# A change to a kernel

A Trainium2 kernel in raw Bass. Each change is traced through the code before it is run; then its result is given, and at the end why.

## The inputs

From the reference program:

~~~python
D_MODEL = 1024
BATCH = 1
SEQ = 256
DEPTH = 2
N_META = 16
GRID_W = 64
NORM_EPS = 1e-6
SC_WIDTH = D_MODEL // 2
SC_KERNEL = 3
GLA_HEADS = 4
GLA_DV = (D_MODEL // 2) // GLA_HEADS
GLA_DK = GLA_DV // 2
GLA_GATE_RANK = 16
GLA_GATE_TAU = 16.0
GLA_CHUNK = 64
MIX_SPLIT_SIZES = [SC_WIDTH] * 3 + [GLA_HEADS * GLA_DK] * 2 + [GLA_HEADS * GLA_DV] * 2 + [GLA_GATE_RANK] * 2
MIX_IN = sum(MIX_SPLIT_SIZES)
ATT_HEAD_DIM = 64
ATT_HEADS = D_MODEL // ATT_HEAD_DIM
ATT_KV_HEADS = 4
ATT_GROUP = ATT_HEADS // ATT_KV_HEADS
ATT_BLOCK = 128
ROPE_THETA = 10000.0
ATT_IN = ATT_HEADS * ATT_HEAD_DIM + 2 * ATT_KV_HEADS * ATT_HEAD_DIM
MOE_GROUPS = 4
MOE_EXPERTS_PER_GROUP = 8
N_EXPERTS = MOE_GROUPS * MOE_EXPERTS_PER_GROUP
MOE_TOP_K = 2
MOE_D_FF = 256
N_EVEN = (DEPTH + 1) // 2
N_ODD = DEPTH // 2
kernel_name = "hybrid_conv_gla_axialgqa_hmoe_encoder"
_drawn_inputs = setup_inputs
def setup_inputs(seed: int = 0) -> dict:
    key = jax.random.key(seed)
    ks = jax.random.split(key, 24)
    nrm = lambda k, shape, scale: jax.random.normal(k, shape, jnp.float32) * scale
    gain = lambda k, shape: 1.0 + 0.02 * jax.random.normal(k, shape, jnp.float32)
    D = D_MODEL
    return {
        "x": nrm(ks[0], (BATCH, SEQ, D), 1.0),
        "meta_tokens": nrm(ks[1], (N_META, D), 1.0),
        "norm_mix": gain(ks[2], (DEPTH, D)),
        "norm_ffn": gain(ks[3], (DEPTH, D)),
        "norm_final": gain(ks[4], (D,)),
        "sc_w_in": nrm(ks[5], (N_EVEN, D, MIX_IN), D ** -0.5),
        "sc_conv_w": nrm(ks[6], (N_EVEN, SC_KERNEL, SC_WIDTH), SC_KERNEL ** -0.5),
        "gla_w_gate_fwd": nrm(ks[7], (N_EVEN, GLA_GATE_RANK, GLA_HEADS * GLA_DK), GLA_GATE_RANK ** -0.5),
        "gla_b_gate_fwd": nrm(ks[8], (N_EVEN, GLA_HEADS * GLA_DK), 0.1),
        "gla_w_gate_bwd": nrm(ks[9], (N_EVEN, GLA_GATE_RANK, GLA_HEADS * GLA_DK), GLA_GATE_RANK ** -0.5),
        "gla_b_gate_bwd": nrm(ks[10], (N_EVEN, GLA_HEADS * GLA_DK), 0.1),
        "gla_norm_w": gain(ks[11], (N_EVEN, GLA_DV)),
        "sc_w_out": nrm(ks[12], (N_EVEN, SC_WIDTH + GLA_HEADS * GLA_DV, D), (SC_WIDTH + GLA_HEADS * GLA_DV) ** -0.5),
        "att_w_in": nrm(ks[13], (N_ODD, D, ATT_IN), D ** -0.5),
        "att_q_norm": gain(ks[14], (N_ODD, ATT_HEAD_DIM)),
        "att_k_norm": gain(ks[15], (N_ODD, ATT_HEAD_DIM)),
        "att_w_out": nrm(ks[16], (N_ODD, ATT_HEADS * ATT_HEAD_DIM, D), (ATT_HEADS * ATT_HEAD_DIM) ** -0.5),
        "moe_w_group": nrm(ks[17], (DEPTH, D, MOE_GROUPS), D ** -0.5),
        "moe_b_group": nrm(ks[18], (DEPTH, MOE_GROUPS), 0.01),
        "moe_w_expert": nrm(ks[19], (DEPTH, D, N_EXPERTS), D ** -0.5),
        "moe_b_expert": nrm(ks[20], (DEPTH, N_EXPERTS), 0.01),
        "moe_w_gate": nrm(ks[21], (DEPTH, N_EXPERTS, D, MOE_D_FF), D ** -0.5),
        "moe_w_up": nrm(ks[22], (DEPTH, N_EXPERTS, D, MOE_D_FF), D ** -0.5),
        "moe_w_down": nrm(ks[23], (DEPTH, N_EXPERTS, MOE_D_FF, D), MOE_D_FF ** -0.5),
    }
def setup_inputs(seed=0):
    import zlib
    import numpy as np
    out = dict(_drawn_inputs(seed))
    spreads = {}
    factors = {'norm_final': 2.876,
     'att_q_norm': 5.905,
     'att_k_norm': 8.0,
     'moe_b_group': 3.386,
     'moe_b_expert': 4.371}
    for name, (base, spread) in spreads.items():
        noise = np.random.default_rng([zlib.crc32(name.encode()), seed]).standard_normal(out[name].shape)
        drawn = base * np.exp(spread * noise) if base else spread * noise
        out[name] = __import__('jax').numpy.asarray(drawn.astype(out[name].dtype))
    for name, factor in factors.items():
        out[name] = (out[name] * factor).astype(out[name].dtype)
    return out
~~~

## The kernel

This version passes the check below. Parts that the changes do not touch are left out, as marked.

~~~python
import concourse.bass as bass
from concourse import mybir
from contextlib import ExitStack
def build_program(nc: bass.Bass, A: dict, out: bass.AP):
    f32 = mybir.dt.float32
    f32r = mybir.dt.float32r
    u32 = mybir.dt.uint32
    i32 = mybir.dt.int32
    ALU = mybir.AluOpType
    ACT = mybir.ActivationFunctionType
    X = mybir.AxisListType.X
    P = 128
    SEQ, D = A["x"].shape[1], A["x"].shape[2]
    NM = A["meta_tokens"].shape[0]
    T = NM + SEQ
    KC = D // P
    TILE_AT = [0, NM, NM + P]
# ... lines 18 to 24 left out
    W = 512
# ... lines 26 to 30 left out
    UNIT = 2048
    RING = 16
    NSPLIT = [len(MIX0_COLS), len(MIX1_COLS)]
    MIX_RING = 8
# ... lines 35 to 52 left out
    with ctx:
        def sb(name, shape, dt=f32):
            return ctx.enter_context(nc.sbuf_tensor(name, shape, dt))
        made = {}
        def sem(name):
            if name not in made:
                made[name] = ctx.enter_context(nc.semaphore(name))
            return made[name]
# ... lines 61 to 63 left out
        with ExitStack() as plain:
            ring = plain.enter_context(nc.sbuf_tensor("ring", [P, RING * UNIT], f32))
            hnT = plain.enter_context(nc.sbuf_tensor("hnT", [P, KC, T], f32))
        slots = [ring[:, i * UNIT:(i + 1) * UNIT] for i in range(RING)]
        mix_lo = [sb(f"mix_lo{i}", [P, UNIT], f32r) for i in range(MIX_RING)]
        scratch = sb("scratch", [P, SCRATCH])
# ... lines 70 to 73 left out
        hnT_hi = sb("hnT_hi", [P, KC, T], f32r)
# ... lines 75 to 85 left out
        gain_att = sb("gain_att", [P, KC])
# ... lines 87 to 95 left out
        hnT_lo = turns.enter_context(nc.sbuf_tensor("hnT_lo", [P, KC, T], f32r))
# ... lines 97 to 102 left out
        def carve(*shape):
            n = 1
            for s in shape:
                n *= s
            ap = area[0][:, spent[0]:spent[0] + n]
            spent[0] += n
            assert spent[0] <= area[0].shape[1], spent[0]
            if len(shape) == 2:
                return ap.rearrange("p (a b) -> p a b", a=shape[0])
            if len(shape) == 3:
                return ap.rearrange("p (a b c) -> p a b c", a=shape[0], b=shape[1])
            return ap
# ... lines 115 to 120 left out
        before = consts[:, 640:768]
# ... lines 122 to 126 left out
        wgate = carve(1, W)[0:2 * RANK + 1, 0, :]
# ... lines 128 to 130 left out
        la = carve(3, W)
# ... lines 132 to 134 left out
        kend = carve(3, W)
# ... lines 136 to 141 left out
        la_tmp = scratch[:, spent[0] - 48 - 2048 - 2048 - 3 * W - 8 * T:][:, 0:3 * W].rearrange("p (a b) -> p a b", a=3)
        yb = kend
        v = hn[:, 0:3, 0:W]
        rs = hn[:, 0:3, W:2 * W]
# ... lines 146 to 148 left out
        vs = carve(3, KVH * HD)
        vm = carve(2, KVH * HD)
        rope_a = carve(QH // 2, HD)
        rope_b = carve(QH // 2, HD)
# ... lines 153 to 159 stand in the diff
        kT1 = carve(KVH, T)
        probs = carve(8, T)
        parts = probs[:, 4:6, :].rearrange("p a b -> p (a b)")[:, 0:W]
        pT = carve(4, 4 * P)
# ... lines 164 to 167 left out
        xT = hnT[:, :, 0:2 * P]
# ... lines 169 to 173 left out
        y = carve(2, W)
# ... lines 175 to 189 left out
        B = [ctx.enter_context(nc.psum_tensor(f"bank{i}", [P, W], f32)) for i in range(8)]
# ... lines 191 to 205 left out
        PROJ, total = {}, 0
        for kind, count in (("g", 1), ("q", 2), ("k", 2), ("v", 4), ("r", 3), ("ax", 4), ("ac", 4), ("ab", 4),
                            ("out0", 6), ("kv", 3), ("q1", 2), ("q2", 2), ("out1", 4)):
            PROJ[kind] = total
# ... lines 210 to 216 stand in the diff
            n = mix_unit(l, 0, 0) + u
            mine = n in MIX_POOL
            return ("mix_lo_pool" if mine else "mix_lo_dve"), sum((i in MIX_POOL) == mine for i in range(n + 1))
        def low_mix(eng, ops, l, u):
            n = mix_unit(l, 0, 0) + u
            slot = u % MIX_RING
            eng.wait_ge(sem("mix_hi"), n + 1)
            ops.tensor_tensor(mix_lo[slot][:, :], slots[slot], mix_buf(u)[:, :].bitcast(f32), ALU.subtract)\
               .then_inc(sem(mix_low_done(l, u)[0]), 1)
        def wait_mix_read(eng, l, b):
            kind, count = MIX_READ[l][b]
            eng.wait_ge(sem("proj_ps"), PROJ[kind] + count)
# ... lines 229 to 235 left out
        SUM_BANK = [2, 3, 4, 5, 2, 3, 4, 5]
# ... lines 237 to 243 left out
        def _(sp):
            sp.dma_start(h[:, 1, :], A["x"][0, 0:P, :]).then_inc(sem("h_in"), 16)
            sp.dma_start(h[:, 2, :], A["x"][0, P:2 * P, :]).then_inc(sem("h_in"), 16)
            sp.dma_start(h[0:NM, 0, :], A["meta_tokens"]).then_inc(sem("h_in"), 16)
            sp.dma_start(gain[:, :], A["norm_mix"][0:1, :].broadcast_to([P, D])).then_inc(sem("gain0_in"), 16)
            sp.dma_start(consts[:, 0:P], A["consts"][:, 0:P]).then_inc(sem("ident_in"), 16)
            def mix_block(l, b, half):
                slot = (2 * b + half) % MIX_RING
                dst = slots[slot].rearrange("p (c n) -> p c n", c=4)
                w_in, w_out = (A["sc_w_in"], A["sc_w_out"]) if l == 0 else (A["att_w_in"], A["att_w_out"])
                cols = MIX0_COLS if l == 0 else MIX1_COLS
                if b < len(cols):
                    src = w_in[0].rearrange("(p c) n -> p c n", c=KC)[:, :, cols[b]:cols[b] + W]
                else:
                    n = b - len(cols)
                    src = w_out[0].rearrange("(c p) n -> p c n", c=KC)[:, :, n * W:(n + 1) * W]
                sp.dma_start(dst, src[:, 4 * half:4 * half + 4, :]).then_inc(sem(f"mix_w{slot}"), 16)
# ... lines 261 to 271 left out
            def first_units0():
                sp.wait_ge(sem("proj_ps"), PROJ["ac"] + 4)
                unit(0, 0)
                unit(0, 1)
                sp.wait_ge(sem("proj_ps"), PROJ["ab"] + 4)
# ... lines 277 to 300 left out
            for b in range(NMIX[0]):
                if b == 2:
                    sp.dma_start(consts[:, P:], A["consts"][:, P:]).then_inc(sem("consts_in"), 16)
                if 2 * b >= MIX_RING:
                    wait_mix_read(sp, 0, b - MIX_RING // 2)
# ... lines 306 to 325 left out
            for b in range(NMIX[1]):
                if 2 * b < MIX_RING:
                    sp.wait_ge(sem("stage_done0"), more0 * NSTAGE + stage_of(NU - RING + 2 * b + 1) + 1)
                else:
                    wait_mix_read(sp, 1, b - MIX_RING // 2)
# ... lines 331 to 339 left out
        def _(pool):
            pool.memset(wgate[:, :], 0.0).then_inc(sem("pool_step"), 1)
            pool.wait_ge(sem("pool_step"), 1)
            pool.memset(gT[2 * RANK:2 * RANK + 1, :], 1.0).then_inc(sem("pool_step"), 1)
            pool.wait_ge(sem("pool_step"), 2)
            pool.dma_start(w_g_in, A["sc_w_in"][0].rearrange("(p c) n -> p c n", c=KC)[:, :, 6 * W:6 * W + 2 * RANK])\
# ... lines 346 to 354 left out
            for u in range(2, 2 * NSPLIT[0], 2):
                low_mix(pool, nc.gpsimd, 0, u)
            pool.dma_start(qk_gain[:, 0, :], A["att_q_norm"].broadcast_to([P, HD])).then_inc(sem("att_params_in"), 16)
            pool.dma_start(qk_gain[:, 1, :], A["att_k_norm"].broadcast_to([P, HD])).then_inc(sem("att_params_in"), 16)
            pool.dma_start(gain_att[:, :], A["norm_mix"][1].rearrange("(p c) -> p c", c=KC)).then_inc(sem("att_params_in"), 16)
# ... lines 360 to 364 left out
                pool.dma_start(b_route[:, l, 0:G], A["moe_b_group"][l:l + 1, :].broadcast_to([P, G])).then_inc(sem("route_in"), 16)
                pool.dma_start(b_route[:, l, G:36], A["moe_b_expert"][l:l + 1, :].broadcast_to([P, 32])).then_inc(sem("route_in"), 16)
            for n in (1, 3, 4):
                src = {1: A["norm_ffn"][0:1, :], 3: A["norm_ffn"][1:2, :], 4: A["norm_final"].rearrange("(a n) -> a n", a=1)}[n]
# ... lines 369 to 379 stand in the diff
            tiles = len(NORM_TILES[n - 1]) if n else 3
            if n == 0:
                eng.wait_ge(sem("h_in"), 48)
            elif n in (1, 3):
# ... lines 384 to 390 left out
        def _(act):
            link = chain(act, "act_chain")
            def norm(n, steps=None):
# ... lines 394 to 401 left out
                def turned(i, t):
                    m = TILE_N[t]
                    act.wait_ge(sem("hnT_ps"), 2 * (HN_BEFORE[n] + i) + 1)
                    nc.scalar.activation(hnT[:, 0:4, TILE_AT[t]:TILE_AT[t] + m], turn_place(n, i, 0), ACT.Copy).then_inc(sem("hnT_act"), 1)
# ... lines 406 to 429 left out
            def transposes_out(n):
                for i, t in enumerate(NORM_TILES[n]):
                    m = TILE_N[t]
                    for half in range(2):
                        act.wait_ge(sem("hnT_ps"), 2 * (HN_BEFORE[n] + i) + half + 1)
                        nc.scalar.activation(hnT_hi[:, 4 * half:4 * half + 4, TILE_AT[t]:TILE_AT[t] + m],
                                             B[half][:, :].rearrange("p (c n) -> p c n", c=4)[:, :, 0:m], ACT.Copy).then_inc(sem("hnT_act"), 1)
            def round_mix(l, b, half):
                u = 2 * b + half
                at = [x % MIX_RING for x in range(2 * NMIX[0])] if l else []
                at += [x % MIX_RING for x in range(u + 1)]
                act.wait_ge(sem(f"mix_w{at[-1]}"), 16 * at.count(at[-1]))
                if u >= MIX_BUFS:
                    b0, half0 = (u - MIX_BUFS) // 2, (u - MIX_BUFS) % 2
                    if half0 == 0:
                        act.wait_ge(sem("mix_used"), l * NSPLIT[0] + b0 + 1)
                    else:
                        wait_mix_read(act, l, b0)
                nc.scalar.activation(mix_buf(u)[:, :], slots[at[-1]], ACT.Copy).then_inc(sem("mix_hi"), 1)
# ... lines 449 to 453 left out
            act.wait_ge(sem("pool_step"), 2)
            act.wait_ge(sem("proj_ps"), PROJ["g"] + 1)
            nc.scalar.activation(gT[0:2 * RANK, :], B[2][0:2 * RANK, 0:T], ACT.Copy).then_inc(sem("g_ev"), 1)
            def q_out(m):
                act.wait_ge(sem("proj_ps"), PROJ["q"] + m + 1)
                nc.scalar.activation(qT[:, m, :], B[3 + m][:, 0:T], ACT.Copy, scale=DK ** -0.5).then_inc(sem("q_ev"), 1)
# ... lines 460 to 464 left out
            for t in range(3):
                n = TILE_N[t]
                act.wait_ge(sem("la_act"), t + 1)
                nc.scalar.activation(la_tmp[0:n, t, :], la_tmp[0:n, t, :], ACT.Exp, scale=-1.0).then_inc(sem("la_act"), 1)
# ... lines 469 to 474 left out
            def vT_out(m):
                act.wait_ge(sem("proj_ps"), PROJ["v"] + m + 1)
                nc.scalar.activation(vT[:, m, :], B[[7, 3, 4, 5][m]][:, 0:T], ACT.Copy).then_inc(sem("vT_ev"), 1)
# ... lines 478 to 483 left out
            for dm in range(4):
# ... lines 485 to 487 left out
                nc.scalar.activation(Ei[:, dm, :], B[LA_BANK[dm]][:, 0:T], ACT.Exp, scale=-1.0).then_inc(sem("E_exp"), 1)
# ... lines 489 to 493 left out
            def gate_out(t):
                n = TILE_N[t]
                act.wait_ge(sem("proj_ps"), PROJ["r"] + t + 1)
# ... lines 497 to 501 left out
            def ax_out(m):
                act.wait_ge(sem("proj_ps"), PROJ["ax"] + m + 1)
                act.wait_ge(sem("clear"), 2)
                nc.scalar.activation(z[:, m, 1:T + 1], B[2 + m % 2][:, 0:T], ACT.Copy).then_inc(sem("ax_ev"), 1)
# ... lines 506 to 525 left out
            round_mix(0, 5, 1)
            act.wait_ge(sem("proj_ps"), PROJ["ab"] + 4)
            for i, t in enumerate((1, 2, 0)):
                n = TILE_N[t]
                act.wait_ge(sem("ybT_ps"), i + 1)
                nc.scalar.activation(hnT[:, 4:8, TILE_AT[t]:TILE_AT[t] + n],
                                     B[OUT_BANK[i]][:, :].rearrange("p (c n) -> p c n", c=4)[:, :, 0:n], ACT.Copy).then_inc(sem("ybT_ev"), 1)
            for half in range(2):
                act.wait_ge(sem("proj_ps"), PROJ["out0"] + 3 + half)
                nc.scalar.activation(y[:, half, :], B[[0, 3][half]][:, :], ACT.Copy).then_inc(sem("parts"), 1)
            def moe(l):
# ... lines 537 to 541 left out
                nc.scalar.activation(logitsT[64:100, TILE_AT[a]:T], B[6][64:100, TILE_AT[a]:T], ACT.Copy).then_inc(sem("logitsT2"), 1)
# ... lines 543 to 546 left out
                def x_out(base, p):
                    for k in (0, 2):
                        act.wait_ge(sem(f"x_ps{l}"), 2 * base + 4 * p + k + 1)
                        nc.scalar.activation(xT[:, 2 * k:2 * k + 2, :], B[0][:, :].rearrange("p (c n) -> p c n", c=2), ACT.Copy).then_inc(sem(f"x_act{l}"), 1)
                def one_round(base):
                    x_out(base, 0)
                    for q in range(NQ):
# ... lines 554 to 556 left out
                        nc.scalar.activation(heT[:, :, :], B[3][:, 0:2 * P].rearrange("p (c n) -> p c n", c=2), ACT.Copy).then_inc(sem(f"heT{l}"), 1)
# ... lines 558 to 560 left out
                        nc.scalar.activation(y[:, 0, :], B[5][:, :], ACT.Copy).then_inc(sem(f"y_act{l}"), 1)
                one_round(0)
                act.wait_ge(sem("rounds_known"), l + 1)
                more = act.value_load(more_rounds[0:1, l:l + 1], min_val=0, max_val=ROUNDS - 1)
                with act.If(more > 0):
                    with act.Fori(0, more) as r:
# ... lines 567 to 586 stand in the diff
            def q_squares(n, i):
                act.wait_ge(sem("proj_ps"), PROJ[("q1", "q2")[n]] + i + 1)
                if n or i:
                    act.wait_ge(sem("head_var"), 3 + 2 * n + i)
                qb = B[[0, 1, 4, 6][2 * n + i]][:, :].rearrange("p (h d) -> p h d", h=8)
# ... lines 592 to 594 left out
            def k_squares(nth, t):
                n = TILE_N[t]
                bank = B[[2, 5, 7][t]]
                if nth > 1:
                    act.wait_ge(sem("head_var"), nth - 1)
                nc.scalar.activation(ksq[0:n, :, :], bank[0:n, 0:256].rearrange("p (h d) -> p h d", h=KVH), ACT.Square).then_inc(sem("k_sq"), 1)
                if t:
                    nc.scalar.activation(vs[:, t, :], bank[:, 256:512], ACT.Copy, scale=stats[:, 2, 3, t:t + 1]).then_inc(sem("kv_raw"), 1)
                else:
                    act.wait_ge(sem("pool_step"), 4)
# ... lines 605 to 619 stand in the diff
            q_squares(1, 1)
            act.wait_ge(sem("kT_ps"), 2 + 1)
            nc.scalar.activation(kT1[:, 0:2, NM:T], B[2][:, :].rearrange("p (a n) -> p a n", a=2), ACT.Copy).then_inc(sem("kT1_ev"), 1)
            act.wait_ge(sem("kT_ps"), 2 + 3)
            nc.scalar.activation(kT1[:, :, 0:NM], B[5][:, 0:KVH * NM].rearrange("p (a n) -> p a n", a=KVH), ACT.Copy).then_inc(sem("kT1_ev"), 1)
            def qT_out(n):
                act.wait_ge(sem("qT_ps"), 2 * n + 1)
                nc.scalar.activation(qT1[:, 4 * n:4 * n + 4, 0:P], B[[0, 4][n]][:, :].rearrange("p (c n) -> p c n", c=4), ACT.Copy).then_inc(sem("qT_act"), 1)
            qT_out(0)
            def exps(p):
                for i in range(2):
                    for o in range(2):
# ... lines 632 to 637 left out
                        nc.scalar.activation(probs[:, 4 * (p % 2) + 2 * i + o, :], B[2 * i + o][:, 0:T], ACT.Exp,
                                             bias=att_max[:, k:k + 1], scale=hstat[:, 3, at:at + 1],
                                             accum_out=att_sum[:, k:k + 1]).then_inc(sem("p_exp"), 1)
            def pT_out(p):
                if p >= 2:
                    act.wait_ge(sem("oT_ps"), p - 1)
                for o in range(2):
                    act.wait_ge(sem("pT_ps"), 3 * p + o + 1)
                    nc.scalar.activation(pT[:, 2 * (p % 2) + o, :], B[4 + o][:, :], ACT.Copy).then_inc(sem("pT_ev"), 1)
            def oT_out(p):
                act.wait_ge(sem("oT_ps"), p + 1)
                nc.scalar.activation(hnT[:, p, 0:2 * P], B[7][:, 0:2 * P], ACT.Copy).then_inc(sem("oT_ev"), 1)
# ... lines 650 to 661 left out
        def _(dve):
# ... lines 663 to 674 left out
            def scale_tile(n, i, inverted=False):
# ... lines 676 to 683 left out
                nc.vector.scalar_tensor_tensor(hn[0:m, t, :], h[0:m, t, :], stats[0:m, n, 3, t:t + 1], gain[0:m, :],
                                               ALU.mult, ALU.mult).then_inc(sem("hn_ready"), 1)
# ... lines 686 to 695 left out
            def transposes_out(n):
                for i, t in enumerate(NORM_TILES[n]):
                    m = TILE_N[t]
                    for half in range(2):
                        part = slice(4 * half, 4 * half + 4)
                        dve.wait_ge(sem("hnT_act"), hnT_count(n) + 2 * i + half + 1)
                        nc.vector.tensor_tensor(hnT_lo[:, part, TILE_AT[t]:TILE_AT[t] + m],
                                                B[half][:, :].rearrange("p (c n) -> p c n", c=4)[:, :, 0:m],
                                                hnT_hi[:, part, TILE_AT[t]:TILE_AT[t] + m].bitcast(f32), ALU.subtract).then_inc(sem("hnT_dve"), 1)
            def turned(n, i):
# ... lines 706 to 708 left out
                nc.vector.tensor_copy(hnT[:, 4:8, TILE_AT[t]:TILE_AT[t] + m], turn_place(n, i, 1)).then_inc(sem("hnT_dve"), 1)
# ... lines 710 to 715 left out
            nc.vector.tensor_tensor(w_g_lo[:, :, :], w_g_in, w_g_hi[:, :, :].bitcast(f32), ALU.subtract).then_inc(sem("clear"), 1)
# ... lines 717 to 720 left out
            for m in range(2):
                dve.wait_ge(sem("proj_ps"), PROJ["k"] + m + 1)
                nc.vector.tensor_copy(kT[:, m, :], B[5 + m][:, 0:T]).then_inc(sem("kT_ev"), 1)
            for t in range(3):
# ... lines 725 to 727 left out
                nc.vector.scalar_tensor_tensor(la[0:n, t, :], la_tmp[0:n, t, :], -1.0 / TAU, la[0:n, t, :], ALU.mult, ALU.add).then_inc(sem("la_ready"), 1)
# ... lines 729 to 731 left out
            nc.vector.tensor_copy(ktok[0:NM, 0, :], B[7][0:NM, 0:256]).then_inc(sem("k_ev"), 1)
# ... lines 733 to 738 left out
            for t in range(3):
                n = TILE_N[t]
                dve.wait_ge(sem("kend_exp"), t + 1)
                for d in range(2):
                    ke = kend[0:n, t, 256 * d:256 * d + 256]
                    nc.vector.tensor_tensor(ke, ke, ktok[0:n, t, :], ALU.mult).then_inc(sem("kend"), 1)
# ... lines 745 to 749 left out
            def update_state(k):
# ... lines 751 to 758 left out
                for m in range(2):
                    nc.vector.scalar_tensor_tensor(state[:, 4 * d + i, m, :], state[:, 4 * d + i - 1, m, :], decay[:, 2 * d + m, j:j + 1], got[:, m, :],
                                                   ALU.mult, ALU.add).then_inc(sem("state"), 1)
            def gate_scaled(t):
# ... lines 763 to 765 left out
                nc.vector.tensor_tensor(r4, r4, gla_gain[0:n, :].unsqueeze(1).to_broadcast([n, HEADS, DV]), ALU.mult).then_inc(sem("rs_ready"), 1)
# ... lines 767 to 770 left out
            for d in range(2):
                nc.vector.tensor_tensor(E[:, 2 * d:2 * d + 2, :], E[:, 2 * d:2 * d + 2, :], qT[:, :, :], ALU.mult).then_inc(sem("qk_dec"), 1)
                nc.vector.tensor_tensor(Ei[:, 2 * d:2 * d + 2, :], Ei[:, 2 * d:2 * d + 2, :], kT[:, :, :], ALU.mult).then_inc(sem("qk_dec"), 1)
# ... lines 774 to 780 left out
            def mask_scores(i, t):
                n = TILE_N[t]
                for hd in range(HEADS):
# ... lines 784 to 786 left out
                    nc.vector.tensor_tensor(masked[0:n, HEADS * (i % 2) + hd, :].rearrange("p (d c) -> p d c", d=2)[:, :, 0:n],
                                            score_place(i, hd)[0:n, :].rearrange("p (d c) -> p d c", d=2)[:, :, 0:n],
                                            fwd_bwd[0:n, :].rearrange("p (d c) -> p d c", d=2)[:, :, 0:n], ALU.mult).then_inc(sem("masked"), 1)
            def head_norm(i, t):
                n = TILE_N[t]
                dve.wait_ge(sem("o_ss"), 4 * i + 4)
                nc.vector.tensor_scalar(oss[0:n, i, 1, :], oss[0:n, i, 0, :], 1.0 / DV, EPS, ALU.mult, ALU.add).then_inc(sem("o_var"), 1)
# ... lines 794 to 796 left out
                for hd in range(HEADS):
                    src = B[OUT_BANK[i] + hd % 2][0:n, (hd // 2) * DV:(hd // 2 + 1) * DV]
                    nc.vector.scalar_tensor_tensor(yb[0:n, t, hd * DV:(hd + 1) * DV], src, oss[0:n, i, 3, hd:hd + 1],
                                                   rs[0:n, t, hd * DV:(hd + 1) * DV], ALU.mult, ALU.mult).then_inc(sem("yb_ready"), 1)
            def conv_input(m):
                dve.wait_ge(sem("proj_ps"), PROJ["ac"] + m + 1)
                dve.wait_ge(sem("ax_ev"), m + 1)
                zz = z[:, m, 1:T + 1]
                nc.vector.tensor_tensor(zz, B[2 + m % 2][:, 0:T], zz, ALU.mult).then_inc(sem("z_ready"), 1)
# ... lines 806 to 828 left out
            dve.wait_ge(sem("proj_ps"), PROJ["ab"] + 4)
            for m in range(4):
                nc.vector.tensor_tensor(hnT[:, m, :], B[YA_BANK[m]][:, 0:T], conv[:, m, :], ALU.mult).then_inc(sem("ya_ready"), 1)
# ... lines 832 to 841 left out
            for half, t in ((0, 1), (0, 2), (0, 0), (1, 0), (1, 1), (1, 2)):
                n = TILE_N[t]
                if t:
                    dve.wait_ge(sem("proj_ps"), PROJ["out0"] + (t if half == 0 else 4 + t))
# ... lines 846 to 853 left out
            def moe(l):
# ... lines 855 to 863 left out
                nc.vector.tensor_copy(logitsT[0:36, TILE_AT[a]:T], B[6][0:36, TILE_AT[a]:T]).then_inc(sem("logitsT"), 1)
# ... lines 865 to 875 left out
                nc.vector.tensor_tensor(expg[:, a:b, :], logits[:, a:b, 0:G], top_g[:, a:b, 0:1].to_broadcast([P, NT, G]),
                                        ALU.subtract).then_inc(sem("gl_shift"), 1)
# ... lines 878 to 900 left out
                nc.vector.tensor_tensor(rstat[:, 3, a:b].unsqueeze(2), top_e[:, a:b, 1:2], top_e[:, a:b, 0:1],
                                        ALU.subtract).then_inc(sem("top_diff"), 1)
# ... lines 903 to 911 left out
                def weigh(pairs, p):
                    dve.wait_ge(sem(f"sel{l}"), pairs + p + 1)
                    nc.vector.tensor_tensor(selg[:, a:b, :, :], sel[:, a:b, :, :], gates[:, a:b, 8 * p:8 * p + 8].unsqueeze(3).to_broadcast([P, NT, 8, SLOTS]),
                                            ALU.mult).then_inc(sem(f"selg{l}"), 1)
# ... lines 916 to 938 left out
                def add_tokens(base, q):
                    for k in range(nadd):
# ... lines 941 to 943 left out
                        hh = h[0:n, t, half * W:(half + 1) * W]
                        nc.vector.tensor_tensor(hh, B[[7, 4][k % 2]][0:n, :], hh, ALU.add).then_inc(sem(f"h_added{l}"), 1)
                def one_round(base, pairs):
# ... lines 947 to 950 left out
                    for q in range(NQ):
                        dve.wait_ge(sem(f"silu{l}"), base + q + 1)
                        nc.vector.tensor_tensor(he, act_g, B[2][:, F:2 * F], ALU.mult).then_inc(sem(f"he{l}"), 1)
# ... lines 954 to 958 left out
                        nc.vector.tensor_copy(selgT[:, TILE_AT[a]:T], B[4][:, TILE_AT[a]:T]).then_inc(sem(f"selgT{l}"), 1)
# ... lines 960 to 970 left out
                with dve.If(more > 0):
                    with dve.Fori(0, more) as r:
                        dve.wait_ge(sem(f"sel{l}"), (r + 1) * (NQ // 2))
                        nc.vector.tensor_scalar(key[:, a:b, :], key[:, a:b, :], -float(SLOTS), None, ALU.add).then_inc(sem(f"key{l}"), 1)
                        dve.wait_ge(sem(f"key{l}"), r + 1)
                        select(0)
# ... lines 977 to 998 stand in the diff
                for k, rows, first in ((0, slice(1, 3), 0), (1, slice(0, 3), 2)):
                    nt = rows.stop - rows.start
                    for e in range(2):
                        last = nc.vector.tensor_tensor(table[:, first:first + nt, e:HD:2], rope[:, kind, rows, :],
                                                qk_gain[:, k, e:HD:2].unsqueeze(1).to_broadcast([P, nt, 32]), ALU.mult)
            link(last)
            def head_stats(sq, first, nth, t):
# ... lines 1006 to 1008 left out
                nc.vector.tensor_scalar(hstat[0:n, 1, at], hstat[0:n, 0, at], 1.0 / HD, eps_var[0:n, t:t + 1], ALU.mult, ALU.add).then_inc(sem("head_var"), 1)
            def rotate(src, dst, row, n):
                nh = src.shape[1]
                cb = rope_c[0:n, row, :].unsqueeze(1).to_broadcast([n, nh, HD])
                sb_ = rope_s[0:n, row, :].unsqueeze(1).to_broadcast([n, nh, HD])
                ra, rb = rope_a[0:n, 0:nh, :], rope_b[0:n, 0:nh, :]
                nc.vector.tensor_tensor(ra, src, cb, ALU.mult)
                link(nc.vector.tensor_tensor(rb, src, sb_, ALU.mult))
                nc.vector.tensor_tensor(dst[:, :, 0:HD:2], ra[:, :, 0:HD:2], rb[:, :, 1:HD:2], ALU.subtract)
                return nc.vector.tensor_tensor(dst[:, :, 1:HD:2], rb[:, :, 0:HD:2], ra[:, :, 1:HD:2], ALU.add)
            def key_tile(nth, t):
# ... lines 1020 to 1026 left out
                nc.vector.tensor_tensor(ks2[0:n, t, :, :].rearrange("p h (a d) -> p h a d", a=2), krot[0:n].unsqueeze(2).to_broadcast([n, KVH, 2, HD]),
                                        hstat[0:n, 3, KVH * t:KVH * t + KVH].unsqueeze(2).unsqueeze(3).to_broadcast([n, KVH, 2, HD]), ALU.mult)\
# ... lines 1029 to 1032 left out
            def query_rotate(n, i):
                rotate(B[[0, 1, 4, 6][2 * n + i]][:, :].rearrange("p (h d) -> p h d", h=8), qs[:, 2 * n + i], i, P).then_inc(sem("q_rotated"), 1)
            def query_scale(n):
                at = slice(16 + 16 * n, 32 + 16 * n)
                dve.wait_ge(sem("head_std"), 5 + 2 * n)
# ... lines 1038 to 1049 stand in the diff
            query_stats(1, 0)
            query_rotate(1, 0)
            query_stats(1, 1)
            dve.wait_ge(sem("kT_ps"), 2 + 2)
            nc.vector.tensor_copy(kT1[:, 2:4, NM:T], B[3][:, :].rearrange("p (a n) -> p a n", a=2)).then_inc(sem("kT1_ev"), 1)
# ... lines 1055 to 1058 left out
            def maxima(p):
                for i in range(2):
# ... lines 1061 to 1067 left out
                    nc.vector.tensor_tensor(att_max[:, k:k + 2], att_rcp[:, k:k + 2], hstat[:, 3, at:at + 2], ALU.mult).then_inc(sem("s_max"), 1)
            def invert(p):
# ... lines 1070 to 1074 left out
                for x in range(4):
                    pr = probs[:, 4 * (p % 2) + x, :]
                    nc.vector.tensor_scalar(pr, pr, att_rcp[:, 4 * p + x:4 * p + x + 1], None, ALU.mult).then_inc(sem("p_ready"), 1)
# ... lines 1078 to 1092 left out
            for half in range(2):
                for i in range(2):
                    k = 2 * half + i
                    dve.wait_ge(sem("proj_ps"), PROJ["out1"] + k + 1)
# ... lines 1097 to 1103 left out
        def _(pe):
            mm = nc.tensor.matmul
# ... lines 1106 to 1119 left out
            def mix_weights(l, b):
                there = [False, False]
                def parts(c, lo, hi):
                    half = c // 4
                    if not there[half]:
                        name, count = mix_low_done(l, 2 * b + half)
                        pe.wait_ge(sem(name), count)
                        there[half] = True
                    u = 2 * b + half
                    cols = slice(c % 4 * W + lo, c % 4 * W + hi)
                    return mix_buf(u)[:, cols], mix_lo[u % MIX_RING][:, cols]
                return parts
            def split_product(dst, left, right, start, stop):
                mm(dst, left[0], right[0], start=start, stop=False)
                mm(dst, left[1], right[0], start=False, stop=False)
                return mm(dst, left[0], right[1], start=False, stop=stop)
            def features(c, lo, hi):
                return hnT_hi[:, c, lo:hi], hnT_lo[:, c, lo:hi]
# ... lines 1138 to 1142 left out
            last.then_inc(sem("proj_ps"), 1)
            def product(dst, sides, closing):
                for c in range(KC):
                    left, right = sides(c)
                    last = split_product(dst, left, right, c == 0, c == KC - 1)
                    if closing and c == KC // 2 - 1:
                        last.then_inc(sem("mix_used"), 1)
                last.then_inc(sem("proj_ps"), 1)
            def feature_major(w, m, bank):
                product(bank[:, 0:T], lambda c: (w(c, m * P, (m + 1) * P), features(c, 0, T)), False)
            def feature_pair(w, pair, banks):
                for half in range(2):
                    for m, bank in zip(pair, banks):
                        for c in range(4 * half, 4 * half + 4):
                            last = split_product(bank[:, 0:T], w(c, m * P, (m + 1) * P), features(c, 0, T), c == 0, c == KC - 1)
                        if half:
                            last.then_inc(sem("proj_ps"), 1)
                    if half == 0:
                        last.then_inc(sem("mix_used"), 1)
            def token_major(w, t, lo, hi, bank, rows=None, closing=False, at=None):
                n = rows or TILE_N[t]
                at = TILE_AT[t] if at is None else at
                product(bank[0:n, 0:hi - lo], lambda c: (features(c, at, at + n), w(c, lo, hi)), closing)
# ... lines 1166 to 1169 left out
            for t in range(3):
                n = TILE_N[t]
                mm(B[t][0:n, :], gT[:, TILE_AT[t]:TILE_AT[t] + n], wgate[:, :], start=True, stop=True).then_inc(sem("la_ps"), 1)
# ... lines 1173 to 1207 left out
            for t in range(3):
# ... lines 1209 to 1211 left out
                mm(B[3 + t][0:n, 256:512], strict_fwd[0:n, 0:n], la[0:n, t, 256:512], start=True, stop=True).then_inc(sem("kend_ps"), 1)
            def chunk_sums(k):
                d, i = k % 2, k // 2
                t, p0, n = CHUNKS[i if d == 0 else 4 - i]
                bank = B[SUM_BANK[k]]
# ... lines 1217 to 1305 left out
            def out_weights(half, c):
                u = 12 + 2 * half + c // 4
                pe.wait_ge(sem(f"mix_w{u % MIX_RING}"), 32)
                return slots[u % MIX_RING][:, c % 4 * W:c % 4 * W + W]
            def out_tile(half, t, bank):
# ... lines 1311 to 1316 left out
                last.then_inc(sem("proj_ps"), 1)
            def out_meta(half, bank):
# ... lines 1319 to 1322 left out
                last.then_inc(sem("proj_ps"), 1)
            def out_meta_sum(half, bank):
                pe.wait_ge(sem("parts"), half + 1)
                pe.wait_ge(sem("w_route"), 4)
                mm(bank[0:NM, :], sum4[:, :], y[:, half, :], start=True, stop=True).then_inc(sem("out_meta"), 1)
# ... lines 1328 to 1335 left out
            def moe(l):
# ... lines 1337 to 1431 left out
                def scatter(r, q):
                    pe.wait_ge(sem(f"selgT{l}"), r * NQ + q + 1)
                    for k in range(nadd):
# ... lines 1435 to 1442 left out
                        mm(B[[7, 4][k % 2]][0:m, :], selgT[:, TILE_AT[t]:TILE_AT[t] + m], y[:, half, :], start=True, stop=True).then_inc(sem(f"sc_ps{l}"), 1)
# ... lines 1444 to 1479 left out
            for c in range(KC):
                nc.tensor.transpose(B[6][:, NM * c:NM * c + NM], h[0:NM, 0, c:D:KC], ident[0:NM, 0:NM])
            wait_h(pe, 2, 2, steps)
            for c in range(KC):
# ... lines 1484 to 1511 stand in the diff
                    for t in (1, 2):
                        last = nc.tensor.transpose(B[2 + x][:, 2 * P * (hv % 2) + P * (t - 1):2 * P * (hv % 2) + P * t], ks2[:, t, hv, :], ident)
                last.then_inc(sem("kT_ps"), 1)
            for hv in range(KVH):
                last = nc.tensor.transpose(B[5][:, NM * hv:NM * hv + NM], ks2[0:NM, 0, hv, :], ident[0:NM, 0:NM])
# ... lines 1517 to 1524 left out
            def att_scores(p):
# ... lines 1526 to 1529 left out
                for i in range(2):
                    for o in range(2):
# ... lines 1532 to 1534 left out
                        mm(B[2 * i + o][:, 0:T], qT1[rows, p, i * P:(i + 1) * P], kT1[rows, p // 2, :],
                           start=True, stop=True).then_inc(sem("s_ps"), 1)
            def turn_probs(p):
# ... lines 1538 to 1541 left out
                for o in range(2):
                    if p:
                        pe.wait_ge(sem("pT_ev"), 2 * (p - 1) + o + 1)
                    for kt in range(2):
                        for i in range(2):
                            last = nc.tensor.transpose(B[4 + o][:, (2 * kt + i) * P:(2 * kt + i + 1) * P],
                                                       probs[:, 4 * (p % 2) + 2 * i + o, NM + kt * P:NM + kt * P + P], ident)
# ... lines 1549 to 1551 left out
                for i in range(2):
                    for o in range(2):
                        last = mm(B[6][32 * o:32 * o + 32, i * P:(i + 1) * P], probs[:, 4 * (p % 2) + 2 * i + o, 0:32], ident, start=True, stop=True)
# ... lines 1555 to 1559 left out
                    pe.wait_ge(sem("pool_step"), 4)
# ... lines 1561 to 1583 left out
            for half in range(2):
                for i in range(2):
                    for c in range(KC):
                        u = 6 + 2 * half + c // 4
                        if i == 0 and c % 4 == 0:
                            pe.wait_ge(sem(f"mix_w{u % MIX_RING}"), 16 * (2 + u // MIX_RING + 1))
                        last = mm(B[2 * half + i][:, :], hnT[:, c, i * P:(i + 1) * P], slots[u % MIX_RING][:, c % 4 * W:c % 4 * W + W], start=(c == 0), stop=(c == KC - 1))
                    last.then_inc(sem("proj_ps"), 1)
# ... lines 1592 to 1625 left out
~~~

## The check

Each version is built for the chip and then run in the instruction-level simulator with its race detector on. The run must end, and the outputs must be finite and agree with the reference within bounds. A version can fail by a data race, a semaphore race, a deadlock, NaN or inf, wrong values, a read of memory that it has not written, or a refusal by the build. The simulator fills memory that was never written with NaN and refuses most reads of bytes that still belong to an earlier tile.

## Change 1, to the kernel above

~~~diff
--- before.py
+++ after.py
@@ -153,7 +153,6 @@
         krot = carve(KVH, HD)
         qsq = carve(QH // 2, HD)
         ksq = carve(KVH, HD)
-        meta_T = carve(KC, 32)
         rope_c = carve(5, HD)
         rope_s = carve(5, HD)
         qT1 = carve(8, 2 * P)
@@ -210,7 +209,7 @@
             total += count
         def mix_unit(l, b, half):
             return 2 * (l * NSPLIT[0] + b) + half
-        MIX_POOL = [mix_unit(0, 0, 0) + u for u in range(2, 2 * NSPLIT[0], 2)] + [mix_unit(1, 0, 0) + u for u in range(3)]
+        MIX_POOL = [mix_unit(0, 0, 0) + u for u in range(2, 2 * NSPLIT[0], 2)]
         def mix_buf(u):
             return mix_hi[2 - u % MIX_BUFS]
         def mix_low_done(l, u):
@@ -369,11 +368,8 @@
                 pool.wait_ge(sem("hn_ready"), HN_BEFORE[n])
                 pool.dma_start(gain[:, :], src.broadcast_to([P, D])).then_inc(sem("gain_in"), 16)
                 if n == 3:
-                    low_mix(pool, nc.gpsimd, 1, 0)
-                    low_mix(pool, nc.gpsimd, 1, 1)
                     pool.memset(pTm[:, :, :], 0.0).then_inc(sem("pool_step"), 1)
                     pool.memset(vm[:, :, :].rearrange("p a b -> p (a b)"), 0.0).then_inc(sem("pool_step"), 1)
-                    low_mix(pool, nc.gpsimd, 1, 2)
                     pool.wait_ge(sem("kv_raw"), 3)
                     pool.dma_start(vm[32:32 + NM, 1, :], vm[0:NM, 0, :]).then_inc(sem("vm_in"), 16)
         def wait_h(eng, n, i, steps):
@@ -567,20 +563,17 @@
                         one_round((r + 1) * NQ)
                 return more
             steps = moe(0)
-            round_mix(1, 0, 0)
-            round_mix(1, 0, 1)
-            for x in range(4):
+            for x in (0, 2):
                 act.wait_ge(sem("featT_ps"), x + 1)
                 for c in (2 * x, 2 * x + 1):
-                    nc.scalar.activation(hnT_hi[:, c, NM:T], B[x][:, 2 * P * (c % 2):2 * P * (c % 2) + 2 * P], ACT.Copy,
-                                         scale=gain_att[:, c:c + 1]).then_inc(sem("featT_hi"), 1)
+                    nc.scalar.activation(hnT[:, c, NM:T], B[x][:, 2 * P * (c % 2):2 * P * (c % 2) + 2 * P], ACT.Copy,
+                                         scale=gain_att[:, c:c + 1]).then_inc(sem("featT_act"), 1)
             act.wait_ge(sem("clear"), 1)
             for t in range(3):
                 m = TILE_N[t]
                 nc.scalar.activation(hn[0:m, t, :], h[0:m, t, :], ACT.Square, accum_out=stats[0:m, 2, 0, t:t + 1]).then_inc(sem("norm_ss"), 1)
             act.wait_ge(sem("norm_var"), upto(2) + 3)
             nc.scalar.activation(stats[:, 2, 2, :], stats[:, 2, 1, :], ACT.Sqrt).then_inc(sem("norm_std"), 3)
-            round_mix(1, 1, 0)
             def head_root(nth, lo, hi, n=P):
                 act.wait_ge(sem("head_var"), nth)
                 nc.scalar.activation(hstat[0:n, 2, lo:hi], hstat[0:n, 1, lo:hi], ACT.Sqrt).then_inc(sem("head_std"), 1)
@@ -605,15 +598,12 @@
                     nc.scalar.activation(vm[0:n, 0, :], bank[0:n, 256:512], ACT.Copy, scale=stats[0:n, 2, 3, 0:1]).then_inc(sem("kv_raw"), 1)
                 head_root(nth, KVH * t, KVH * t + KVH, n)
             act.wait_ge(sem("rstd_att"), 1)
-            round_mix(1, 1, 1)
             act.wait_ge(sem("proj_ps"), PROJ["kv"] + 3)
             nc.scalar.activation(parts, B[4][:, :], ACT.Copy).then_inc(sem("parts"), 1)
             k_squares(1, 1)
             k_squares(2, 2)
-            round_mix(1, 2, 0)
             act.wait_ge(sem("kv_meta"), 1)
             k_squares(3, 0)
-            round_mix(1, 2, 1)
             q_squares(0, 0)
             q_squares(0, 1)
             q_squares(1, 0)
@@ -977,22 +967,20 @@
                         one_round((r + 1) * NQ, (r + 1) * (NQ // 2))
                 return more
             moe(0)
-            nc.vector.memset(meta_T[:, :, NM:32], 0.0)
-            for x in range(4):
-                dve.wait_ge(sem("featT_hi"), 2 * x + 2)
+            dve.wait_ge(sem("featT_ps"), 1)
+            nc.vector.tensor_tensor(hnT[:, :, 0:NM], B[6][:, 0:KC * NM].rearrange("p (c n) -> p c n", c=KC),
+                                    gain_att[:, :].unsqueeze(2).to_broadcast([P, KC, NM]), ALU.mult).then_inc(sem("featT_dve"), 1)
+            for x in (1, 3):
+                dve.wait_ge(sem("featT_ps"), x + 1)
                 for c in (2 * x, 2 * x + 1):
-                    nc.vector.scalar_tensor_tensor(hnT_lo[:, c, NM:T], B[x][:, 2 * P * (c % 2):2 * P * (c % 2) + 2 * P], gain_att[:, c:c + 1],
-                                                   hnT_hi[:, c, NM:T].bitcast(f32), ALU.mult, ALU.subtract).then_inc(sem("featT_lo"), 1)
-                if x == 0:
-                    nc.vector.tensor_tensor(meta_T[:, :, 0:NM], B[6][:, 0:KC * NM].rearrange("p (c n) -> p c n", c=KC),
-                                            gain_att[:, :].unsqueeze(2).to_broadcast([P, KC, NM]), ALU.mult).then_inc(sem("meta_T"), 1)
+                    nc.vector.tensor_scalar(hnT[:, c, NM:T], B[x][:, 2 * P * (c % 2):2 * P * (c % 2) + 2 * P], gain_att[:, c:c + 1], None, ALU.mult)\
+                      .then_inc(sem("featT_dve"), 1)
             for i in range(3):
                 mean_square(2, i)
             dve.wait_ge(sem("norm_var"), upto(2) + 3)
             link(nc.vector.tensor_scalar(eps_var[:, :], stats[:, 2, 1, :], EPS, None, ALU.mult))
             dve.wait_ge(sem("norm_std"), upto(2) + 3)
             nc.vector.reciprocal(stats[:, 2, 3, :], stats[:, 2, 2, :]).then_inc(sem("rstd_att"), 1)
-            low_mix(dve, nc.vector, 1, 3)
             dve.wait_ge(sem("att_params_in"), 64)
             link(nc.vector.tensor_scalar(qk_gain[:, 0, :], qk_gain[:, 0, :], HD ** -0.5, None, ALU.mult))
             for table, kind in ((rope_c, 0), (rope_s, 1)):
@@ -1038,12 +1026,10 @@
                 link(nc.vector.reciprocal(hstat[:, 3, at], hstat[:, 2, at]))
             key_tile(1, 1)
             key_tile(2, 2)
-            low_mix(dve, nc.vector, 1, 4)
             dve.wait_ge(sem("kv_meta"), 1)
             key_tile(3, 0)
             query_stats(0, 0)
             query_rotate(0, 0)
-            low_mix(dve, nc.vector, 1, 5)
             query_stats(0, 1)
             query_rotate(0, 1)
             query_scale(0)
@@ -1484,28 +1470,30 @@
                 last = nc.tensor.transpose(B[c // 2][:, 2 * P * (c % 2) + P:2 * P * (c % 2) + 2 * P], h[:, 2, c:D:KC], ident)
                 if c % 2:
                     last.then_inc(sem("featT_ps"), 1)
-            w = mix_weights(1, 0)
+            def att_weights(u):
+                pe.wait_ge(sem(f"mix_w{u % MIX_RING}"), 16 * (2 + u // MIX_RING + 1))
+                return slots[u % MIX_RING]
+            def query_tile(b, t, bank):
+                for c in range(KC):
+                    last = mm(bank[:, :], hnT[:, c, TILE_AT[t]:TILE_AT[t] + P], att_weights(2 * b + c // 4)[:, c % 4 * W:c % 4 * W + W], start=(c == 0), stop=(c == KC - 1))
+                last.then_inc(sem("proj_ps"), 1)
             for c in range(KC):
-                pe.wait_ge(sem("featT_lo"), c + 1)
+                pe.wait_ge(sem(("featT_act", "featT_dve")[c // 2 % 2]), 2 * (c // 4) + c % 2 + 1 + c // 2 % 2)
+                w = att_weights(c // 4)
                 for t in (1, 2):
-                    last = split_product(B[[5, 7][t - 1]][:, :], features(c, TILE_AT[t], TILE_AT[t] + P), w(c, 0, W), c == 0, c == KC - 1)
+                    last = mm(B[[5, 7][t - 1]][:, :], hnT[:, c, TILE_AT[t]:TILE_AT[t] + P], w[:, c % 4 * W:c % 4 * W + W], start=(c == 0), stop=(c == KC - 1))
                     if c == KC - 1:
                         last.then_inc(sem("proj_ps"), 1)
                 if c % 4 == 3:
-                    pe.wait_ge(sem("meta_T"), 1)
-                    for part in range(2):
-                        for j in range(4):
-                            last = mm(B[4][32 * j:32 * j + 32, :], meta_T[:, c - 3 + j, :], w(c - 3 + j, 0, W)[part].bitcast(f32),
-                                      start=(c == 3 and part == 0), stop=(c == 7 and part == 1))
-                    last.then_inc(sem("mix_used" if c == 3 else "proj_ps"), 1)
-            w = mix_weights(1, 1)
-            token_major(w, 1, 0, W, B[0])
+                    for j in range(4):
+                        last = mm(B[4][32 * j:32 * j + 32, :], hnT[:, c - 3 + j, 0:32], w[:, j * W:(j + 1) * W], start=(c == 3), stop=(c == 7))
+            last.then_inc(sem("proj_ps"), 1)
+            query_tile(1, 1, B[0])
             pe.wait_ge(sem("parts"), 3)
             mm(B[2][0:NM, :], sum4[:, :], parts, start=True, stop=True).then_inc(sem("kv_meta"), 1)
-            token_major(w, 2, 0, W, B[1], closing=True)
-            w = mix_weights(1, 2)
-            token_major(w, 1, 0, W, B[4])
-            token_major(w, 2, 0, W, B[6], closing=True)
+            query_tile(1, 2, B[1])
+            query_tile(2, 1, B[4])
+            query_tile(2, 2, B[6])
             pe.wait_ge(sem("rotated"), 3)
             for x in range(2):
                 for hv in (2 * x, 2 * x + 1):
~~~

### Trace

1. The hunks in order.
   - Carve list: `meta_T` (KC×32 = 256 floats) goes, so later carves move down 1 KiB.
   - `MIX_POOL`: the three layer 1 units go.
   - Pool, `n == 3`: three `low_mix` calls go; the memsets of `pTm` and `vm` stay.
   - ScalarE: the layer 1 `round_mix` calls go. Features c = 0, 1, 4, 5 go from banks 0 and 2 to `hnT`, counted by `featT_act`.
   - VectorE: meta columns from bank 6, and c = 2, 3, 6, 7 from banks 1 and 3, go to `hnT`, counted by `featT_dve`. Its `low_mix` calls go.
   - TensorE: fp32 products from `hnT` and `slots`, banks 5, 7, 4, 0, 1, 4, 6, waiting on `mix_w{slot}`.

2. Are the weights in place at each read? `att_weights(u)` waits for `16 * (2 + u // MIX_RING + 1)`. Layer 0 loads 16 units (its last are 12 to 15 in `out_weights`), two per slot, so 32. For u = 0, 3 and 5 the wait is 48, which is the third load. Unit u holds four c blocks of W columns, and `c % 4 * W` selects one. The DMA view `(p c) n` matches `h[:, 2, c:D:KC]`. This closes.

3. Do the feature waits count correctly? `featT_act` reaches 1, 2 for c = 0, 1 and 3, 4 for c = 4, 5. `featT_dve` is 1 for meta, 2, 3 for c = 2, 3 and 4, 5 for c = 6, 7. The PE expression `2 * (c // 4) + c % 2 + 1 + c // 2 % 2` gives c=0: 1, c=1: 2, c=2: 2, c=3: 3, c=4: 3, c=5: 4, c=6: 4, c=7: 5. Each matches. The meta matmuls at c = 3 have already passed `featT_dve` ≥ 3, so columns 0:16 are written.

4. Are the meta sums right with `hnT[:, c, 0:32]` in place of a zero-padded tile? Columns 16 to 31 hold real tokens, which fill rows 16 to 31 of each 32-row group. `sum4` yields NM = 16 rows, and the old operand had its padding there. The contents of `sum4` are left out; layer 0 also uses it over a 128-row operand. The values are finite. Quadrant j gets one `start` at c = 3 and accumulates at c = 7; the Trainium skill's PSUM page keeps groups in different quadrants of one bank independent. No fault is established here.

5. Do banks collide? TensorE writes bank 0 for `query_tile(1, 1)` after `featT_act` ≥ 4, so ScalarE is done with banks 0 and 2. `featT_dve` ≥ 5 covers banks 1, 3 and 6. Bank 4 is rewritten only after `parts` ≥ 3, ScalarE's copy from it. `proj_ps` rises by three for kv and two for each of q1 and q2, as `PROJ` expects. The new VectorE operations each take one PSUM tensor input and write fp32 SBUF, which is legal.

6. Is `h` final when ScalarE squares it, now that its largest `featT_ps` wait is 3 and not 4? Every `featT_ps` increment stands after `wait_h(pe, 2, 2, steps)`, so even the first one carries it. VectorE's first write to `hnT` waits for the same semaphore, which follows TensorE's MoE reads of `xT` in program order. Closed. `gain_att` has no printed wait beside ScalarE's feature reads before or after, so its ordering lies in left-out lines.

7. Which waits left with the Pool calls? The old Pool order at n = 3 was the gain DMA, then `low_mix(pool, nc.gpsimd, 1, 0)`, which executes `eng.wait_ge(sem("mix_hi"), n + 1)` with n = 12, so 13. The thirteenth `mix_hi` came from `round_mix(1, 0, 0)`, standing after `steps = moe(0)` on ScalarE and after a `mix_w0` count of 48, itself behind `stage_done0`. Thus the memsets could not start before layer 0's MoE was over on ScalarE. The new order is:
   `pool.wait_ge(sem("hn_ready"), HN_BEFORE[n])`, the gain DMA, `pool.memset(pTm[:, :, :], 0.0)`, `pool.memset(vm[:, :, :]...)`.
   Nothing stands between them.

8. When does `hn_ready` reach `HN_BEFORE[3]`? `scale_tile` increments it once per normalized tile. It must be met before norm 3, since the gain row it guards serves norm 3. Norm 2 takes its gain from `gain_att`, and its printed code contains no `scale_tile`; Pool loads gain rows into `gain` only for n = 1, 3, 4. So the count is reached when norm 1's tiles are written, ahead of the expert rounds of `moe(0)`. The memsets can therefore run while layer 0's experts are being computed.

9. What lies under `vm` at that time? `ring` is allocated inside `with ExitStack() as plain:`, which closes before `mix_lo` is allocated. `ring` is 16 × 8 KiB = 128 KiB; the eight `mix_lo` tiles take 64 KiB, and `scratch` follows. Released space is handed out again, so `mix_lo` lies over slots 0 to 7 and `scratch` starts at slot 8. A disjoint layout would need 192 KiB plus `hnT`, `hnT_hi`, `hnT_lo`, `mix_hi`, `h`, `hn` and `scratch` itself, past the about 208 KiB the Trainium skill's SBUF page gives as usable. `vm` is carved beside `vs`, `rope_a`, `probs` and `pT`, which need tens of KiB. The exact area is in left-out lines, but the printed sizes point to `scratch`.

10. Are slots 8 to 15 live in `moe(0)`? `RING` is 16, and the layer 1 weight loader waits for `stage_of(NU - RING + 2 * b + 1)`, the last use of each ring slot by an expert unit. Hence expert weights arrive by DMA in all sixteen slots and TensorE reads them there throughout `moe(0)`. A Pool memset of `vm` has no edge to those DMA writes or matmul reads. The removed `mix_hi` wait was the printed edge. The remaining `kv_raw` wait comes after the memsets.

11. Does the shift of later carves add trouble? Their slot boundaries depend on left-out lines, so this stays undecided. Space only shrinks.

12. The new TensorE counts, banks and operands hold. The fault lies in the deleted Pool calls: their `mix_hi` wait kept two memsets behind layer 0's MoE, and now only an `hn_ready` count from before its rounds precedes them. The likely first report is an unordered write by Pool against weight DMA or matmul reads in the shared ring bytes. Zeroed weights, hence wrong values, would follow where the memset lands late, but the detector should speak first. The residual doubt is the unseen placement of `vm` and `pTm`.

Verdict before the run: it fails with a data race (chance of passing: 14 in 100).

### Result

The version failed with a data race.

~~~text
RaceCondition: Single-core race (core 0)
WRITE(scratch) without proper synchronization with prior op WRITE(ring) that updates weights0_3 to 112, but this WRITE only waited on weights0_3 >= 0. The prior op is SDMA packets on HWDGE queue of SP (qSPDynamicHW) engines 0,1,2,3,4,5,6,7,8,9,10,11,12,13,14,15 (#40 on engine 0).
Prior Instruction I-100 :  SP DMACopy out=[dt.float32@ring_set+30720:[[32768, 128], [1, 1024]]] in=[dt.float32@in_moe_w_gate_set+1835008:[[2048, 128], [1, 1024]]] queue=qSPDynamicHW mode=Copy oob_is_err=True cce_op=AluOpType.bypass single_packet=False ant_dge_precooked=True  update:S[weights0_3]+=16
Current Instruction I-1036 :  PL Memset out=[dt.float32@scratch_set+14912:[[15872, 128], [1, 512]]] mode=Const constant=0  update:S[pool_step]++1
~~~

## Trying a fix

Steps 7 to 10 found this fault. The memset I-1036 at scratch+14912 lies in slot 15, beside ring+30720, where SP's DMA raised weights0_3 to 112. It is likely `pTm`, not `vm`: `rope_a` would overrun 15872. One wait on TensorE's `featT_ps` orders both.

~~~diff
--- before.py
+++ after.py
@@ -369,4 +369,5 @@
                 pool.dma_start(gain[:, :], src.broadcast_to([P, D])).then_inc(sem("gain_in"), 16)
                 if n == 3:
+                    pool.wait_ge(sem("featT_ps"), 1)
                     pool.memset(pTm[:, :, :], 0.0).then_inc(sem("pool_step"), 1)
                     pool.memset(vm[:, :, :].rearrange("p a b -> p (a b)"), 0.0).then_inc(sem("pool_step"), 1)
~~~

TensorE raises `featT_ps` after its layer 0 expert matmuls, which need the weights landed, so both memsets follow the ring's last writes and reads. The gain DMA stays ahead of the wait, and TensorE needs `pool_step` 4 only later, so no deadlock is expected. Risks are hidden faults: VectorE's read of `gain_att` now without ScalarE's `featT_hi`, and later carves moved by 256 floats. Passing is more likely than not. Chance of passing: 70 in 100.

The patched version passed the check.

The run confirms that the added wait is enough in the simulator; the patched version was not run on a chip. It cures the fault and keeps the change. That TensorE's layer 0 expert matmuls stand before its `featT_ps` and wait for the weights rests on left-out lines. ScalarE's `featT_act` could have been waited for instead. "the ring's last writes and reads" is false: `mix_block(1, ...)` loads slots again; layer 0's expert traffic is meant. The run names neither memset, and it shows no fault at `gain_att` or the moved carves.

## Why change 1 failed

The rule comes from the message: a Pool write to shared bytes needs synchronization with the earlier DMA write to them. Before the change, the `mix_hi` wait inside the first deleted `low_mix` call gave both memsets that order, through ScalarE's `moe(0)`. The new wait gives it through TensorE, whose matmuls complete in program order, as the Trainium skill's PSUM page says.

A chip would likely be harmed too: zeros could land on weights still to be read, or a load on the cleared tile. Not run.

The trace in hindsight. The forecast was right. Step 7 decided it, finding the lost `mix_hi` wait of 13; steps 9 and 10 put `scratch` over live slots 8 to 15. The result settles that placement: 16384 + 14912 = 31296 falls inside slot 15.

Step 10 is false in "the last use of each ring slot": the loader's printed `stage_done0` waits are for b = 0 to 3, units NU − 15, NU − 13, NU − 11 and NU − 9, four waits for mix slots 0 to 7. The message itself shows slot 15 holding expert weights.

Step 8 rested on the left-out `HN_BEFORE`, step 9 on the left-out area assignment. Steps 9 and 10 argue from `vm`, but the reported memset is that of `pTm`: `vm` would end at 15424, and `rope_a`, carved right after it with 512 floats, would reach 15936 and trip the assertion in `carve`. Whether `vm` overlaps live slots stays open.

To carry over. When calls are deleted from an engine's queue, list the waits inside them and check which later reads and writes on that queue relied on those waits, above all writes to a buffer allocated over a released one.
